# A change to a kernel

A Trainium2 kernel in raw Bass. Each change is traced through the code before it is run; then its result is given, and at the end why.

## The inputs

From the reference program:

~~~python
D_MODEL = 1024
BATCH = 1
SEQ = 1024
DEPTH = 1
DEC_BATCH = 8
DEC_SEQ = 4
PAST_LEN = 8192
PAGE_SIZE = 128
GROUP_DIM = 64
W_A = 6 * GROUP_DIM
W_B = 4 * GROUP_DIM
W_C = 6 * GROUP_DIM
D_MIX = W_A + W_B + W_C
D_IN = 2 * W_A + W_B + 3 * W_C
CONV_A_WIDTH = 31
CONV_A_HIST = CONV_A_WIDTH - 1
POOL_WINDOWS = (2, 4, 8, 16)
POOL_GROUP = W_B // len(POOL_WINDOWS)
POOL_HIST = max(POOL_WINDOWS) - 1
CONV_C_WIDTH = 3
CONV_C_HIST = CONV_C_WIDTH - 1
N_EXPERT_GROUPS = 4
EXPERTS_PER_GROUP = 4
N_EXPERTS = N_EXPERT_GROUPS * EXPERTS_PER_GROUP
TOP_K = 2
D_EXPERT = 512
LN_EPS = 1e-5
DEEPNORM_ALPHA = (2 * DEPTH) ** 0.25
DEEPNORM_BETA = (8 * DEPTH) ** -0.25
kernel_name = 'hybrid_conv_pool_shortconv_hiermoe_step'
_drawn_inputs = setup_inputs
def setup_inputs(seed: int = 0) -> dict:
    key = jax.random.key(seed)
    ks = jax.random.split(key, 32)
    f = jnp.float32
    nrm = lambda k, shape, s: jax.random.normal(k, shape, f) * s
    L = DEPTH
    return {
        'x_prompt': nrm(ks[0], (BATCH, SEQ, D_MODEL), 1.0),
        'x_sample': nrm(ks[1], (DEC_BATCH, DEC_SEQ, D_MODEL), 1.0),
        'state_conv_a': nrm(ks[2], (L, DEC_BATCH, CONV_A_HIST, W_A), 0.5),
        'state_pool_b': nrm(ks[3], (L, DEC_BATCH, POOL_HIST, W_B), 1.0),
        'state_conv_c': nrm(ks[4], (L, DEC_BATCH, CONV_C_HIST, W_C), 0.5),
        'w_in': nrm(ks[5], (L, D_MODEL, D_IN), D_MODEL ** -0.5),
        'b_in': nrm(ks[6], (L, D_IN), 0.02),
        'conv_a_w': nrm(ks[7], (L, CONV_A_WIDTH, W_A), CONV_A_WIDTH ** -0.5),
        'conv_a_b': nrm(ks[8], (L, W_A), 0.02),
        'ln_a_g': 1.0 + nrm(ks[9], (L, W_A), 0.02),
        'ln_a_b': nrm(ks[10], (L, W_A), 0.02),
        'w_pool': nrm(ks[11], (L, len(POOL_WINDOWS), POOL_GROUP, POOL_GROUP), POOL_GROUP ** -0.5),
        'pool_scale': 1.0 + nrm(ks[12], (L, W_B), 0.1),
        'conv_c_w': nrm(ks[13], (L, CONV_C_WIDTH, W_C), CONV_C_WIDTH ** -0.5),
        'w_out': nrm(ks[14], (L, D_MIX, D_MODEL), DEEPNORM_BETA * D_MIX ** -0.5),
        'b_out': nrm(ks[15], (L, D_MODEL), 0.02),
        'ln1_g': 1.0 + nrm(ks[16], (L, D_MODEL), 0.02),
        'ln1_b': nrm(ks[17], (L, D_MODEL), 0.02),
        'w_router_group': nrm(ks[18], (L, D_MODEL, N_EXPERT_GROUPS), D_MODEL ** -0.5),
        'b_router_group': nrm(ks[19], (L, N_EXPERT_GROUPS), 0.01),
        'w_router_expert': nrm(ks[20], (L, D_MODEL, N_EXPERTS), D_MODEL ** -0.5),
        'b_router_expert': nrm(ks[21], (L, N_EXPERTS), 0.01),
        'w_gate': nrm(ks[22], (L, N_EXPERTS, D_MODEL, D_EXPERT), D_MODEL ** -0.5),
        'w_up': nrm(ks[23], (L, N_EXPERTS, D_MODEL, D_EXPERT), D_MODEL ** -0.5),
        'w_down': nrm(ks[24], (L, N_EXPERTS, D_EXPERT, D_MODEL), DEEPNORM_BETA * D_EXPERT ** -0.5),
        'ln2_g': 1.0 + nrm(ks[25], (L, D_MODEL), 0.02),
        'ln2_b': nrm(ks[26], (L, D_MODEL), 0.02),
    }
def setup_inputs(seed=0):
    import zlib
    import numpy as np
    out = dict(_drawn_inputs(seed))
    spreads = {}
    factors = {'conv_a_b': 4.577,
     'ln_a_g': 20.035,
     'ln_a_b': 41.254,
     'b_out': 11.719,
     'b_router_group': 22.072,
     'b_router_expert': 20.41,
     'ln2_g': 21.992,
     'ln2_b': 21.958,
     'pool_scale': 3.786,
     'state_conv_c': 2.714}
    for name, (base, spread) in spreads.items():
        noise = np.random.default_rng([zlib.crc32(name.encode()), seed]).standard_normal(out[name].shape)
        drawn = base * np.exp(spread * noise) if base else spread * noise
        out[name] = __import__('jax').numpy.asarray(drawn.astype(out[name].dtype))
    for name, factor in factors.items():
        out[name] = (out[name] * factor).astype(out[name].dtype)
    return out
~~~

## The kernel

This version passes the check below. Parts that the changes do not touch are left out, as marked.

~~~python
from contextlib import ExitStack
import concourse.bass as bass
from concourse import mybir
F32 = mybir.dt.float32
F32R = mybir.dt.float32r
BF16 = mybir.dt.bfloat16
I32 = mybir.dt.int32
U32 = mybir.dt.uint32
ALU = mybir.AluOpType
ACT = mybir.ActivationFunctionType
AX = mybir.AxisListType.X
ds = bass.ds
P = 128
D = 1024
SEQ, DECB, DECT = 1024, 8, 4
NS = DECB * DECT
TOK = SEQ + NS
KD = D // P
NT = (TOK + P - 1) // P
GRP = TOK // 3
LASTP = SEQ - 2 * GRP
WA, WB, WC = 384, 256, 384
CA, CB, CC = WA // P, WB // P, WC // P
D_IN = 2 * WA + WB + 3 * WC
NCH = D_IN // P
TAPS, HA = 31, 30
HB = 15
HC = 2
NG, EPG = 4, 4
NE = NG * EPG
F = 512
KF = F // P
EPS = 1e-5
ALPHA = 2.0 ** 0.25
MAXT = (2 * TOK + NE * (P - 1)) // P
NTAB = MAXT + 2
YT = MAXT + 1
BLK_VAL, BLK_GATE, BLK_U, BLK_BG, BLK_CG, BLK_H = 0, CA, 2 * CA, 2 * CA + CB, 2 * CA + CB + CC, 2 * CA + CB + 2 * CC
ORDER = ([b for c in range(CA) for b in (BLK_VAL + c, BLK_GATE + c)] + [BLK_U, BLK_U + 1]
         + [b for c in range(CC) for b in (BLK_CG + c, BLK_H + c)] + [BLK_BG + c for c in range(CC)])
LA, LAS = HA + SEQ, HA + DECT
EXTA = CA * (LA + DECB * LAS)
LB, LBS = HB + SEQ, HB + DECT
LC, LCS = HC + SEQ, HC + DECT
OFF_B = 2 * 2 * D
OFF_C = OFF_B + CB * (LB + DECB * LBS)
OFF_STAGE = OFF_C + CC * (LC + DECB * LCS)
OFF_BC = 4 * 2 * D
RAWW = OFF_BC + 3 * D
class Tally:
    def __init__(self, sem):
        self.sem, self.n = sem, 0
    def __call__(self, ins, by=1):
        ins.then_inc(self.sem, by)
        self.n = self.n + by
        return self.n
def build(nc, x_prompt, x_sample, st_a, st_b, st_c, w_in, b_in, conv_a_w, conv_a_b, ln_a_g, ln_a_b,
          w_pool, pool_scale, conv_c_w, w_out, b_out, ln1_g, ln1_b, w_rg, b_rg, w_re, b_re,
          w_gate, w_up, w_down, ln2_g, ln2_b, y_p, y_s, na_p, na_s, nb_p, nb_s, nc_p, nc_s):
    x1_dram = nc.dram_tensor("x1_rows", (TOK, D), F32).ap()
    y_dram = nc.dram_tensor("expert_rows", (YT * P, D), F32).ap()
    xp, xs = x_prompt[0], x_sample.rearrange("b t d -> (b t) d")
    yp, ys = y_p[0], y_s.rearrange("b t d -> (b t) d")
    with ExitStack() as ctx:
        def sb(name, shape, dt):
            return ctx.enter_context(nc.sbuf_tensor(name, shape, dt))
        sems = {}
        def S(name):
            if name not in sems:
                sems[name] = ctx.enter_context(nc.semaphore(name))
            return sems[name]
        BIG = sb("BIG", [P, 2 * KD * TOK], F32R)
        WD = sb("WD", [P, 2 * KF * D], F32R)
        TH = sb("TH", [P, 3 * D], F32R)
        RAW = sb("RAW", [P, RAWW], F32)
        MIX = sb("MIX", [P, KD * TOK], F32)
        F2 = sb("F2", [P, 4 * TOK], F32)
        C = sb("C", [P, 912], F32)
        TRI = sb("TRI", [P, 2, P], BF16)
        NTI = sb("NTI", [P, 2 * NE + 1], I32)
        PS = ctx.enter_context(nc.psum_tensor("PS", [P, 8, 512], F32))
        col = [0]
        def const(n):
            a = col[0]
            col[0] += n
            assert col[0] <= 912
            return C[:, a:a + n]
# ... lines 88 to 94 left out
        def pcol(block):
            return pcB[:, block:block + 1] if isinstance(block, int) else pcB[:, ds(block, 1)]
        COL_CB, COL_G, COL_B, COL_PS, COL_CW = NCH, NCH + 3, NCH + 6, NCH + 9, NCH + 11
# ... lines 98 to 102 left out
        xe = TH[:, 0:2 * D].rearrange("p (s k m) -> p s k m", s=2, k=KD)
        he = TH[:, 2 * D:3 * D].rearrange("p (s k m) -> p s k m", s=2, k=KF)
        def ext(off, chunks, length, slen):
            a = RAW[:, off:off + chunks * length].rearrange("p (c t) -> p c t", c=chunks)
            o = off + chunks * length
            b = RAW[:, o:o + chunks * DECB * slen].rearrange("p (c b t) -> p c b t", c=chunks, b=DECB)
            return a, b
# ... lines 110 to 123 left out
        def mx(n):
            a = moff[0]
            moff[0] += n
            assert moff[0] <= KD * TOK
            return MIX[:, a:a + n]
        def bank(b, n=512, rows=P):
            return PS[0:rows, b, 0:n]
        def rows_of(i):
            return P if i < NT - 1 else TOK - (NT - 1) * P
        rc = rcnt.rearrange("p (c t) -> p c t", c=CB)
        L = wpool[:, 0:NT * 20].rearrange("p (i c) -> p i c", i=NT)
# ... lines 135 to 140 left out
        it = mx(NTAB)
# ... lines 142 to 146 left out
        OHB = mx(2 * NT * NE).rearrange("p (k i e) -> p k i e", k=2, i=NT)
# ... lines 148 to 164 left out
        xg, yrow, hid = F2[:, 0:D], F2[:, TOK:TOK + D], F2[:, 2 * TOK:2 * TOK + F]
# ... lines 166 to 177 left out
        PER_A, PER_B = P // LAS, P // LBS
# ... lines 179 to 183 left out
        jobs = ([(f"a{j}", "state_out_a", j + 1) for j in range(3)]
                + [(n, "state_out_bc", j + 2) for j, n in enumerate(("b01", "b2", "a3"))]
                + [(f"p{c}{g}", "pool_out", 3 * c + g + 1) for c in range(CB) for g in range(3)]
                + [(f"m{g}", "centred", 3 * (g + 1)) for g in range(3)]
                + [(n, "state_out_bc", j + 5) for j, n in enumerate(("c0", "c1"))]
                + [(f"v{g}", "stdev_a", g + 1) for g in range(3)])
        job_no = {name: j for j, (name, _, _) in enumerate(jobs)}
        MB = {name: 6 + j % 2 for j, (name, _, _) in enumerate(jobs)}
        def misc_ready(eng, name):
            eng.wait_ge(S("misc_done"), job_no[name] + 1)
        def taps(eng, c, n, w_of, bias, P_, S_, out, sem, base):
            for j in range(n):
                parts = [(out[:, ds(c, 1), h * 512:(h + 1) * 512],
                          P_[:, ds(c, 1), j + h * 512:j + (h + 1) * 512]) for h in range(2)]
                parts.append((out[:, ds(c, 1), SEQ:].rearrange("p a (b t) -> p (a b) t", b=DECB),
                              S_[:, ds(c, 1), :, j:j + DECT].rearrange("p a b t -> p (a b) t")))
                for h, (o, a) in enumerate(parts):
                    if j == 0 and bias is not None:
                        ins = eng.tensor_scalar(o, a, w_of(j), bias, ALU.mult, ALU.add)
                    elif j == 0:
                        ins = eng.tensor_scalar(o, a, w_of(j), None, ALU.mult)
                    else:
                        eng.wait_ge(sem, base + 3 * (j - 1) + h + 1)
                        ins = eng.scalar_tensor_tensor(o, a, w_of(j), o, ALU.mult, ALU.add)
                    ins.then_inc(sem, 1)
        N_U, N_C, N_BG = 2 * CA, 2 * CA + CB, 2 * CA + CB + 2 * CC
        LO_MOST, LO_REST = (0, 2, 3, 4), (1, 5)
        POOL_SCALES = (1, 4)
        DVE_SCALES = tuple(i for i in range(NT) if i not in POOL_SCALES)
        def lo_sem(u):
            return S("unit_lo_most" if u in LO_MOST else "unit_lo_rest")
        def wait_lo(eng, e, u):
            units = LO_MOST if u in LO_MOST else LO_REST
            eng.wait_ge(lo_sem(u), len(units) * e + units.index(u) + 1)
        def lo_unit(eng, e, u):
            h, l = unit_parts(u)
            eng.wait_ge(S("unit_hi"), 6 * e + u + 1)
            eng.tensor_tensor(l, unit_raw(u), h.bitcast(F32), ALU.subtract).then_inc(lo_sem(u), 1)
        def unit_parts(u):
            if u < 4:
                return wo[:, 0, 2 * u:2 * u + 2, :], wo[:, 1, 2 * u:2 * u + 2, :]
            return wd[:, 0, 2 * (u - 4):2 * (u - 3), :], wd[:, 1, 2 * (u - 4):2 * (u - 3), :]
        def unit_raw(u):
            return unit[u].rearrange("p (k n) -> p k n", k=2)
        def first_last(eng, e):
            return [eng.value_load(NTI[0:1, ds(e + h * NE, 1)], min_val=0, max_val=MAXT - 1) for h in range(2)]
        def expert_tiles(eng, tile):
            eng.wait_ge(S("counts_ready"), 3)
            def one(e, splits):
                first, last = first_last(eng, e)
                with eng.If(first < last):
                    with eng.Fori(first, last) as t:
                        tile(t, e, False)
                tile(last, e, splits)
            with eng.Fori(0, NE - 1) as e:
                one(e, True)
            one(NE - 1, False)
        def load_unit(sp, e, u):
            if u < 4:
                for h, w in enumerate((w_gate, w_up)):
                    src = w[0, ds(e, 1)].rearrange("a (p k) f -> p (a k) f", p=P)[:, 2 * u:2 * u + 2, :]
                    sp.dma_start(unit_raw(u)[:, :, h * F:(h + 1) * F], src).then_inc(S(f"unit_raw{u}"), 16)
            else:
                v = u - 4
                src = w_down[0, ds(e, 1), v * 2 * P:(v + 1) * 2 * P, :].rearrange("a (k p) n -> p (a k) n", p=P)
                sp.dma_start(unit_raw(u), src).then_inc(S(f"unit_raw{u}"), 16)
        def mix_lo(eng, i):
            M = rows_of(i)
            eng.wait_ge(S("mix_hi"), i + 1)
            eng.tensor_tensor(mhl[:, i % 2, 1, :, 0:M], mix[:, :, i * P:i * P + M],
                               mhl[:, i % 2, 0, :, 0:M].bitcast(F32), ALU.subtract).then_inc(S("mix_lo"), 1)
        def wo_lo(eng, u):
            eng.wait_ge(S("wo_hi"), u + 1)
            eng.tensor_tensor(unit_parts(u)[1], unit_raw(u), unit_parts(u)[0].bitcast(F32), ALU.subtract
                              ).then_inc(S("wo_lo"), 1)
        block = ctx.enter_context(nc.Block())
        @block.sync
        def _(sp):
            def load_x(i):
                sp.dma_start(xrow[i][0:rows_of(i)], xs if i == NT - 1 else xp[i * P:(i + 1) * P, :]
                             ).then_inc(S(f"x_rows{i}"), 16)
            def load_w(n, q, block_):
                src = w_in[0, :, ds(block_ * P, P)].rearrange("(k p) m -> p k m", p=P)
                sp.dma_start(wraw[q].rearrange("p (k m) -> p k m", k=KD), src).then_inc(S(f"win_raw{q}"), 16)
            load_w(0, 0, ORDER[0])
            for i in range(NT):
# ... lines 270 to 286 left out
            def win_pair(n, b0, b1):
                for q, b in enumerate((b0, b1)):
                    sp.wait_ge(S("win_lo"), n + q - 1)
                    load_w(n + q, q, b)
# ... lines 291 to 302 left out
            def load_wo(u):
                sp.dma_start(unit_raw(u), w_out[0, u * 2 * P:(u + 1) * 2 * P, :].rearrange("(k p) n -> p k n", p=P)
                             ).then_inc(S(f"wo_raw{u}"), 16)
            def load_t(i):
                sp.dma_start(trow[(i + 2) % 3][0:rows_of(i)], xs if i == NT - 1 else xp[i * P:(i + 1) * P, :]
                             ).then_inc(S(f"x_again{i % 3}"), 16)
# ... lines 309 to 336 left out
            for i in range(NT):
                sp.wait_ge(S("x1_ready"), i + 1)
                M = rows_of(i)
                sp.dma_start(x1_dram[i * P:i * P + M, :], trow[(i + 2) % 3][0:M]).then_inc(S("x1_stored"), 16)
                if i + 3 < NT:
                    sp.wait_ge(S("x1_stored"), 16 * (i + 1))
                    sp.wait_ge(S("x1_turned"), i + 1)
                    load_t(i + 3)
                if i == 0:
                    for u in range(4):
                        sp.wait_ge(S("wo_lo"), u + 1)
                        load_unit(sp, 0, u)
            sp.wait_ge(S("mix_lo"), NT)
            for u in (4, 5):
                load_unit(sp, 0, u)
            with sp.Fori(1, NE) as e:
                for u in range(6):
                    wait_lo(sp, e - 1, u)
                    load_unit(sp, e, u)
            sp.wait_ge(S("counts_ready"), 3)
            _first, last = first_last(sp, NE - 1)
            with sp.Fori(last + 1, YT) as t:
                sp.dma_start(y_dram[ds(t * P, P), :], x1_dram[0:P, :]).then_inc(S("rest_filled"), 16)
            for u in range(6):
                wait_lo(sp, NE - 1, u)
            for i in range(NT):
                M = rows_of(i)
                sp.dma_start(x1c[i][0:M], x1_dram[i * P:i * P + M, :]).then_inc(S(f"x1_back{i}"), 16)
            sp.dma_start(bc_g2, ln2_g[0:1, :].to_broadcast((P, D))).then_inc(S("ln2_rows"), 16)
            sp.dma_start(bc_b2, ln2_b[0:1, :].to_broadcast((P, D))).then_inc(S("ln2_rows"), 16)
            for i in range(NT):
                sp.wait_ge(S("out_ready"), i + 1)
                sp.dma_start(ys if i == NT - 1 else yp[i * P:(i + 1) * P, :], x1c[i][0:rows_of(i)]
                             ).then_inc(S("stored"), 16)
            sp.wait_ge(S("stored"), 16 * NT)
        @block.gpsimd
        def _(pool):
            own = Tally(S("pool_setup"))
            def then(ins):
                pool.wait_ge(own.sem, own(ins))
            own(pool.memset(ident, 0.0))
            own(pool.memset(ones, 1.0))
# ... lines 379 to 383 left out
            own(pool.iota(tpos, [[1, HB + 1]], base=1, channel_multiplier=0, allow_small_or_imprecise_dtypes=True))
            pool.wait_ge(own.sem, own.n)
            pool.affine_select(out=ident, in_=ident, compare_op=ALU.not_equal, fill=1.0, base=0,
                               pattern=[[-1, P]], channel_multiplier=1).then_inc(S("ident_ready"), 1)
            pool.affine_select(out=TRI[:, 0, :], in_=TRI[:, 0, :], compare_op=ALU.is_gt, fill=0.0, base=0,
                               pattern=[[1, P]], channel_multiplier=-1).then_inc(S("ident_ready"), 1)
            def win_lo(n, q):
                pool.wait_ge(S("win_hi"), n + 1)
                pool.tensor_tensor(win[:, q, 1], wraw[q].rearrange("p (k m) -> p k m", k=KD),
                                   win[:, q, 0].bitcast(F32), ALU.subtract).then_inc(S("win_lo"), 1)
            def gate_mul(m, n, P_, S_, c, hist):
                pool.wait_ge(S("projected"), n)
                pool.wait_ge(S("history_in"), 4)
                p_, s_ = P_[:, ds(c, 1), hist:hist + SEQ], S_[:, ds(c, 1), :, hist:hist + DECT]
                pool.tensor_tensor(p_, p_, gs[:, 0:SEQ].rearrange("p (a t) -> p a t", a=1), ALU.mult
                                   ).then_inc(S("gate_mul"), 1)
                pool.tensor_tensor(s_, s_, gs[:, SEQ:].rearrange("p (a b t) -> p a b t", a=1, b=DECB), ALU.mult
                                   ).then_inc(S("gate_mul"), 1)
# ... lines 402 to 419 left out
            def window_sum(c, i):
                lo, step = 2 ** (i + 1) - 1, 2 ** i
                a = bP[:, c] if i == 0 else t[(i - 1) % 2]
                b = bS[:, c] if i == 0 else u[(i - 1) % 2]
                if i > 0:
                    pool.wait_ge(sums.sem, sums.n)
                sums(pool.tensor_tensor(t[i % 2][:, lo:LB], a[:, lo:LB], a[:, lo - step:LB - step], ALU.add))
                sums(pool.tensor_tensor(u[i % 2][:, :, lo:LBS], b[:, :, lo:LBS], b[:, :, lo - step:LBS - step],
                                        ALU.add))
            def minus_token(c):
                pool.wait_ge(sums.sem, sums.n)
                m = mix[:, CA + c]
                for h in range(2):
# ... lines 433 to 438 left out
                pool.wait_ge(S("window_scaled"), c + 1)
                pool.tensor_tensor(m[:, 0:SEQ], m[:, 0:SEQ], bP[:, c, HB:], ALU.subtract).then_inc(S("pooled"), 1)
                ms = m[:, SEQ:].rearrange("p (b t) -> p b t", b=DECB)
                pool.tensor_tensor(ms, ms, bS[:, c, :, HB:], ALU.subtract).then_inc(S("pooled"), 1)
            def short_conv(c):
                o, p1, p2 = prods[c]
                pool.wait_ge(S("tap_products"), c + 1)
                pool.tensor_tensor(o, o, p1, ALU.add).then_inc(S("short_conv"), 1)
                pool.wait_ge(S("short_conv"), 2 * c + 1)
                pool.tensor_tensor(o, o, p2, ALU.add).then_inc(S("short_conv"), 1)
# ... lines 449 to 479 left out
            for i in range(NT - 1):
                M = rows_of(i)
                r = trow[(i + 2) % 3][0:M]
                if i + 2 < NT:
                    mix_lo(pool, i + 2)
                else:
                    pool.wait_ge(S("mix_lo"), NT)
                    for dst, n, base, step, mult in ((ig, P, 0, 1, 0), (it, NTAB, 0, 1, 0), (tokid[:, 0:NT], NT, 0, P, 0),
# ... lines 488 to 493 left out
                pool.tensor_tensor(r, r, bc_b1[0:M], ALU.add).then_inc(S("x1_ready"), 1)
            pool.memset(carrier[:, 0:1], 0.0).then_inc(S("y_free"), 1)
            pool.memset(carrier[:, 1:2], 0.0).then_inc(S("y_copied"), 1)
            def gather(t):
                pool.tensor_copy(idxc, table[:, ds(t, 1)]).then_inc(S("index_copied"), 1)
                pool.wait_ge(S("index_copied"), t + 1)
                pool.tensor_tensor(carrier[:, 0:1], epsc, epsc, ALU.add)
                pool.indirect_dma_start(xg, None, x1_dram, bass.IndirectOffsetOnAxis(ap=idxc, axis=0)
                                        ).then_inc(S("rows_in"), 16)
            for u in (0, 2, 3, 4, 5):
                if u == 5:
                    pool.wait_ge(S("unit_lo_rest"), 1)
                lo_unit(pool, 0, u)
            pool.wait_ge(S("table_ready"), 1)
            pool.wait_ge(S("x1_stored"), 16 * NT)
            gather(0)
            pool.wait_ge(S("xe_turned"), 1)
            gather(1)
            def tile(t, e, last):
                if last:
                    lo_unit(pool, e + 1, LO_REST[0])
                pool.wait_ge(S("xe_turned"), t + 2)
                gather(t + 2)
                pool.wait_ge(S("y_copied"), t + 2)
                pool.dma_start(y_dram[ds(t * P, P), :], yrow).then_inc(S("y_stored"), 16)
                if last:
                    lo_unit(pool, e + 1, LO_REST[1])
                pool.wait_ge(S("y_stored"), 16 * t + 16)
                pool.tensor_tensor(carrier[:, 1:2], epsc, epsc, ALU.add).then_inc(S("y_free"), 1)
# ... lines 523 to 527 left out
            pool.wait_ge(S("y_stored"), 16 * last + 16)
            pool.wait_ge(S("rows_in"), 16 * last + 48)
            pool.tensor_tensor(carrier[:, 2:3], epsc, epsc, ALU.add)
            def gather_y(i):
                M = rows_of(i)
                if i >= 4:
                    pool.wait_ge(S("y_summed"), i - 3)
                for c in range(2):
                    pool.indirect_dma_start(yg[2 * (i % 4) + c][0:M], None, y_dram,
                                            bass.IndirectOffsetOnAxis(ap=slot[0:M, c, i:i + 1], axis=0)
                                            ).then_inc(S(f"y_back{i % 4}"), 16)
# ... lines 539 to 541 left out
            for i in range(NT):
                M = rows_of(i)
# ... lines 544 to 554 left out
        def _(act):
            def win_hi(n, q):
                act.wait_ge(S(f"win_raw{q}"), 16 * ((n - q) // 2 + 1) if isinstance(n, int) else (n - q) * 8 + 16)
                act.activation(win[:, q, 0], wraw[q].rearrange("p (k m) -> p k m", k=KD), ACT.Copy
                               ).then_inc(S("win_hi"), 1)
            win_hi(0, 0)
            def x_hi(i, q, M):
                act.wait_ge(S("x_turned"), i + 1)
                for h in range(2):
                    act.activation(xT[:, 0, 4 * h:4 * h + 4, ds(i * P, M)],
                                   bank(2 * q + h).rearrange("p (k m) -> p k m", k=4)[:, :, 0:M], ACT.Copy
                                   ).then_inc(S("x_hi"), 1)
# ... lines 567 to 571 left out
            def evacuate(n, q, col_, func, dst_p, dst_s):
                act.wait_ge(S("multiplied"), n + 1)
                b = pcol(col_)
                for g in range(2):
                    act.activation(dst_p(g * GRP, GRP), bank(3 * q + g, GRP), func, bias=b)
                act.activation(dst_p(2 * GRP, LASTP), bank(3 * q + 2, LASTP), func, bias=b)
                act.activation(dst_s, bank(3 * q + 2, GRP)[:, LASTP:].rearrange("p (b t) -> p b t", b=DECB),
                               func, bias=b).then_inc(S("projected"), 1)
            def to_ext(n, q, col_, P_, S_, c, hist, func=ACT.Identity):
                evacuate(n, q, col_, func,
                         lambda a, m: P_[:, ds(c, 1), hist + a:hist + a + m].rearrange("p a t -> p (a t)"),
                         S_[:, ds(c, 1), :, hist:hist + DECT].rearrange("p a b t -> p (a b) t"))
            def to_gs(n, q, col_, func):
                evacuate(n, q, col_, func, lambda a, m: gs[:, a:a + m],
                         gs[:, SEQ:].rearrange("p (b t) -> p b t", b=DECB))
            act.wait_ge(S("vectors_ready"), 2)
            def gated(c):
                to_ext(2 * c, 0, BLK_VAL + c, aP, aS, c, HA)
                win_hi(2 * c + 2, 0)
                if not (isinstance(c, int) and c == 0):
                    act.wait_ge(S("gate_mul"), 2 * c)
                to_gs(2 * c + 1, 1, BLK_GATE + c, ACT.Sigmoid)
                win_hi(2 * c + 3, 1)
# ... lines 595 to 600 left out
            def window_scale(c):
                act.wait_ge(S("window_sums"), 4 if c == 0 else 12)
                m = mix[:, CA + c]
                for h in range(2):
                    r = slice(64 * h, 64 * h + 64)
                    w = winv[r, c:c + 1]
                    act.activation(m[r, HB + 1:SEQ], wsum_p[h][r, 2 * HB + 1:LB], ACT.Copy, scale=w)
                    mm = act.activation(m[r, SEQ:].rearrange("p (b t) -> p b t", b=DECB), wsum_s[h][r, :, HB:],
                                        ACT.Copy, scale=w)
                mm.then_inc(S("window_scaled"), 1)
            def tap_products(c):
                act.wait_ge(S("gate_mul"), 2 * (CA + c + 1))
                if c > 0:
                    act.wait_ge(S("short_conv"), 2 * c)
                for j in range(3):
                    w = pcol(COL_CW + j * CC + c)
                    act.activation(prods[c][j][:, 0:SEQ], cP[:, c, j:j + SEQ], ACT.Copy, scale=w)
                    mm = act.activation(prods[c][j][:, SEQ:].rearrange("p (b t) -> p b t", b=DECB),
                                        cS[:, c, :, j:j + DECT], ACT.Copy, scale=w)
                mm.then_inc(S("tap_products"), 1)
            act.wait_ge(S("rcnt_ready"), 1)
            window_scale(0)
            for c in range(CC):
# ... lines 624 to 631 left out
                if c == 1:
                    window_scale(1)
            def state_out(name, dst, rows, n, sem):
                misc_ready(act, name)
                act.activation(dst[0:rows], bank(MB[name], n, rows), ACT.Copy).then_inc(S(sem), 1)
            for j in range(3):
                state_out(f"a{j}", out_a[:, j, :], min(PER_A, DECB - PER_A * j) * LAS, WA, "state_out_a")
# ... lines 639 to 653 left out
            def square(g):
                act.wait_ge(S("centred"), 3 * (g + 1))
                if g > 0:
                    misc_ready(act, f"v{g - 1}")
                act.activation(squares, mix[:, 0:CA, g * GRP:(g + 1) * GRP], ACT.Square).then_inc(S("squared"), 1)
# ... lines 659 to 662 left out
            def deviation(g):
                misc_ready(act, f"v{g}")
                act.activation(stdev[g], bank(MB[f"v{g}"], GRP), ACT.Sqrt, bias=epsc, scale=1.0 / WA
                               ).then_inc(S("stdev_a"), 1)
# ... lines 667 to 673 left out
            def swish(g):
                for c in range(CA):
                    act.wait_ge(S("ln_a_norm"), 3 * g + c + 1)
                    m = mix[:, c, g * GRP:(g + 1) * GRP]
                    act.activation(m, m, ACT.Silu, bias=pcol(COL_B + c), scale=pcol(COL_G + c)
                                   ).then_inc(S("swished"), 1)
            def wo_hi(u):
                act.wait_ge(S("xT_used" if u < 3 else "multiplied"), u + 1 if u < 3 else NCH)
                act.wait_ge(S(f"wo_raw{u}"), 16)
                act.activation(unit_parts(u)[0], unit_raw(u), ACT.Copy).then_inc(S("wo_hi"), 1)
            def mix_hi(i):
                M = rows_of(i)
                act.activation(mhl[:, i % 2, 0, :, 0:M], mix[:, :, i * P:i * P + M], ACT.Copy).then_inc(S("mix_hi"), 1)
            swish(0)
            wo_hi(0)
# ... lines 689 to 698 left out
            def turn_copy(i):
                M = rows_of(i)
                act.wait_ge(S("x1_turned"), i + 1)
                act.wait_ge(S("routed"), i)
                act.activation(x1T[:, :, 0:M], PS[:, 4:6, :].rearrange("p b (k m) -> p (b k) m", k=4)[:, :, 0:M],
                               ACT.Copy).then_inc(S("x1T_ready"), 1)
            def hi_unit(e, u):
                h, _l = unit_parts(u)
                act.wait_ge(S(f"unit_raw{u}"), (32 if u < 4 else 16) * (e + 1))
                act.activation(h, unit_raw(u), ACT.Copy).then_inc(S("unit_hi"), 1)
            for i in range(NT):
                M = rows_of(i)
# ... lines 711 to 731 left out
            act.activation(g36[4], g36[3], ACT.Exp).then_inc(S("exps"), 1)
            act.wait_ge(S("logits_less"), 2)
            act.activation(g9[5], g9[4], ACT.Exp).then_inc(S("exps"), 1)
            for u in (4, 5):
                hi_unit(0, u)
            def xe_hi(t):
                act.wait_ge(S("xe_turned"), t + 1)
                act.activation(xe[:, 0], PS[:, 2:4, :].rearrange("p b (k m) -> p (b k) m", k=4), ACT.Copy
                               ).then_inc(S("xe_hi"), 1)
            xe_hi(0)
            def tile(t, e, last):
                act.wait_ge(S("first_half"), t + 1)
                act.activation(hid[:, 0:256], bank(0)[:, 0:256], ACT.Silu).then_inc(S("silu_done"), 1)
                act.wait_ge(S("hid_turned"), 2 * t + 1)
                act.activation(he[:, 0, 0:2, :], bank(4)[:, 0:256].rearrange("p (k m) -> p k m", k=2), ACT.Copy
                               ).then_inc(S("he_hi"), 1)
                if last:
                    for u in (0, 1):
                        act.wait_ge(S("unit_used"), 6 * t + u + 1)
                        hi_unit(e + 1, u)
                act.wait_ge(S("unit_used"), 6 * t + 4)
                act.activation(hid[:, 256:512], bank(1)[:, 0:256], ACT.Silu).then_inc(S("silu_done"), 1)
                xe_hi(t + 1)
                act.wait_ge(S("hid_turned"), 2 * t + 2)
                act.activation(he[:, 0, 2:4, :], bank(4)[:, 256:512].rearrange("p (k m) -> p k m", k=2), ACT.Copy
                               ).then_inc(S("he_hi"), 1)
                if last:
                    for u in (2, 3):
                        hi_unit(e + 1, u)
                act.wait_ge(S("unit_used"), 6 * t + 6)
                act.wait_ge(S("y_free"), t + 1)
                act.activation(yrow, PS[:, 5:7, :].rearrange("p b n -> p (b n)"), ACT.Copy).then_inc(S("y_copied"), 1)
                if last:
                    for u in (4, 5):
                        hi_unit(e + 1, u)
            expert_tiles(act, tile)
            def diagonals(i):
                for c in range(2):
                    act.activation(diag[:, i % 2, c], ident, ACT.Copy, scale=wgt[:, c, i:i + 1]
                                   ).then_inc(S("diag_made"), 1)
            diagonals(0)
            diagonals(1)
            for i in range(NT):
                M = rows_of(i)
                act.wait_ge(S(f"x1_back{i}"), 16)
                act.activation(x1c[i][0:M], x1c[i][0:M], ACT.Copy, scale=ALPHA).then_inc(S("x1_alpha"), 1)
            for i in range(NT):
                M = rows_of(i)
# ... lines 780 to 788 left out
        def _(dve):
            own = Tally(S("dve_setup"))
            for c in range(CB):
                for h in range(2):
                    w = 2.0 ** (2 * c + h + 1)
                    own(dve.memset(winv[64 * h:64 * h + 64, c:c + 1], 1.0 / w))
                    own(dve.memset(wmin[64 * h:64 * h + 64, c:c + 1], w))
            dve.wait_ge(own.sem, own.n)
            dve.wait_ge(S("ident_ready"), 2)
            for c in range(CB):
                own(dve.tensor_scalar(rc[:, c], tpos, wmin[:, c:c + 1], None, ALU.min))
            dve.wait_ge(own.sem, own.n)
            dve.reciprocal(rcnt, rcnt).then_inc(S("rcnt_ready"), 1)
            def x_lo(i, q, M):
                for h in range(2):
                    dve.wait_ge(S("x_hi"), 2 * i + h + 1)
                    dve.tensor_tensor(xT[:, 1, 4 * h:4 * h + 4, ds(i * P, M)],
                                      bank(2 * q + h).rearrange("p (k m) -> p k m", k=4)[:, :, 0:M],
                                      xT[:, 0, 4 * h:4 * h + 4, ds(i * P, M)].bitcast(F32), ALU.subtract
                                      ).then_inc(S("x_lo"), 1)
# ... lines 809 to 824 left out
            def conv_a(c):
                dve.wait_ge(S("gate_mul"), 2 * (c + 1))
                taps(dve, c, TAPS, lambda j: pcA[:, ds(j * CA + c, 1)], pcol(COL_CB + c), aP, aS, mix,
                     S("conv_taps"), 3 * TAPS * c)
# ... lines 829 to 836 left out
            def norm_a(g):
                dve.wait_ge(S("stdev_a"), g + 1)
                dve.reciprocal(stdev[g], stdev[g]).then_inc(S("rstd_a"), 1)
                dve.wait_ge(S("rstd_a"), g + 1)
                for c in range(CA):
                    m = mix[:, c, g * GRP:(g + 1) * GRP]
                    dve.tensor_tensor(m, m, stdev[g], ALU.mult).then_inc(S("ln_a_norm"), 1)
            def short_mul(c):
                dve.wait_ge(S("multiplied"), N_BG + c + 1)
                dve.wait_ge(S("short_conv"), 2 * (c + 1))
                for g in range(3):
                    m = mix[:, 5 + c, g * GRP:(g + 1) * GRP]
                    dve.scalar_tensor_tensor(m, bank(3 * (c % 2) + g, GRP), pcol(BLK_BG + c), m, ALU.add, ALU.mult
                                             ).then_inc(S("short_done"), 1)
# ... lines 851 to 861 left out
            dve.wait_ge(S("ln1_rows"), 48)
            def stats(i, r, sem):
                q, M = i % 2, rows_of(i)
                for h in range(2):
                    dve.bn_stats(bn[q][0:M, h], r[:, h * 512:(h + 1) * 512]).then_inc(S("bn_steps" + sem), 1)
                dve.wait_ge(S("bn_steps" + sem), 2 * (i + 1))
                dve.bn_aggr(mv[q][0:M], bn[q][0:M].rearrange("p h s -> p (h s)")).then_inc(S("stats" + sem), 1)
            def scales(i, sem):
                q, M = i % 2, rows_of(i)
                dve.wait_ge(S("stdev" + sem), i + 1)
                dve.reciprocal(rstd[q][0:M], sd[q][0:M]).then_inc(S("norm" + sem), 1)
                dve.wait_ge(S("norm" + sem), 2 * i + 1)
                dve.scalar_tensor_tensor(nmr[q][0:M], mv[q][0:M, 0:1], -1.0, rstd[q][0:M], ALU.mult, ALU.mult
                                         ).then_inc(S("norm" + sem), 1)
            def logits(i):
                M = rows_of(i)
                dve.wait_ge(S("routed"), i + 1)
                dve.tensor_tensor(L[0:M, i, :], bank(6, NG + NE, M), brt[0:M], ALU.add).then_inc(S("logits"), 1)
            for i in range(NT):
                M = rows_of(i)
# ... lines 882 to 890 left out
                if i >= 2:
                    dve.wait_ge(S("x1_normed"), i - 1)
                stats(i, r, "1")
                scales(i, "1")
                if i > 1:
                    logits(i - 2)
            dve.wait_ge(S("x1_normed"), NT)
            dve.wait_ge(S("x1_scaled"), NT - 1)
            dve.tensor_tensor(r, r, bc_g1[0:M], ALU.mult).then_inc(S("x1_scaled"), 1)
            dve.wait_ge(S("x1_scaled"), NT)
            dve.wait_ge(S("x1_ready"), NT - 1)
            dve.tensor_tensor(r, r, bc_b1[0:M], ALU.add).then_inc(S("x1_ready"), 1)
            lo_unit(dve, 0, 1)
            logits(NT - 2)
            logits(NT - 1)
            step = Tally(S("route_steps"))
            def do(ins):
                dve.wait_ge(step.sem, step(ins))
            def over(a, n):
                return a.rearrange("p (i o) -> p i o", o=1).to_broadcast((P, NT, n))
            def last4(a):
                return a.rearrange("p (o c) -> p o c", o=1).to_broadcast((P, NT, NG))
            dve.wait_ge(S("logits"), NT)
            dve.wait_ge(S("logits_cleared"), 1)
            dve.wait_ge(S("route_consts"), 5)
            G, E = L[:, :, 0:NG], L[:, :, NG:]
            def first_max(v, top, eq, ohv, m):
                do(dve.tensor_reduce(top, v, AX, ALU.max))
                do(dve.tensor_tensor(eq, v, over(top, NG), ALU.is_equal))
                do(dve.tensor_tensor(eq, eq, last4(dsc), ALU.mult))
                do(dve.tensor_reduce(m, eq, AX, ALU.max))
                do(dve.tensor_tensor(ohv, last4(dsc), over(m, NG), ALU.is_equal))
            gmax, gsum, gp, v1, dv, ex, v2, m9, w1, rs = g9
            eq, ohg, oh1, gd, ge, esel, oh2, esel2 = g36
            first_max(G, gmax, eq, ohg, m9)
            dve.tensor_tensor(gd, G, over(gmax, NG), ALU.subtract).then_inc(S("logits_less"), 1)
            do(dve.tensor_tensor(prod, E.rearrange("p i (g j) -> p i g j", g=NG),
                                 ohg.rearrange("p i (g o) -> p i g o", o=1).to_broadcast((P, NT, NG, EPG)), ALU.mult))
# ... lines 929 to 931 left out
            first_max(esel2, v2, eq, oh2, m9)
            dve.tensor_tensor(dv, v2, v1, ALU.subtract).then_inc(S("logits_less"), 1)
            for OH, oh in ((OH1, oh1), (OH2, oh2)):
                do(dve.tensor_tensor(OH, ohg.rearrange("p i (g o) -> p i g o", o=1).to_broadcast((P, NT, NG, EPG)),
# ... lines 936 to 983 left out
            do(dve.tensor_tensor(wgt[:, 0], rs, gp, ALU.mult))
            do(dve.tensor_tensor(wgt[:, 1], wgt[:, 0], ex, ALU.mult))
            dve.wait_ge(S("table_sum"), 1)
            do(dve.tensor_copy(tabf, bank(6, 2 * NTAB)))
            dve.tensor_tensor(table, tabf[:, 0:NTAB], tabf[:, NTAB:], ALU.add).then_inc(S("table_ready"), 1)
            def xe_lo(t):
                dve.wait_ge(S("xe_hi"), t + 1)
                dve.tensor_tensor(xe[:, 1], PS[:, 2:4, :].rearrange("p b (k m) -> p (b k) m", k=4),
                                  xe[:, 0].bitcast(F32), ALU.subtract).then_inc(S("xe_lo"), 1)
            xe_lo(0)
            def tile(t, e, last):
                def hidden(h):
                    dve.wait_ge(S("silu_done"), 2 * t + h + 1)
                    v = hid[:, h * 256:(h + 1) * 256]
                    dve.tensor_tensor(v, v, bank(h)[:, 256:512], ALU.mult).then_inc(S("hidden"), 1)
                def he_lo(h):
                    dve.wait_ge(S("he_hi"), 2 * t + h + 1)
                    dve.tensor_tensor(he[:, 1, 2 * h:2 * h + 2, :],
                                      bank(4)[:, h * 256:(h + 1) * 256].rearrange("p (k m) -> p k m", k=2),
                                      he[:, 0, 2 * h:2 * h + 2, :].bitcast(F32), ALU.subtract).then_inc(S("he_lo"), 1)
                hidden(0)
                he_lo(0)
                if last:
                    lo_unit(dve, e + 1, 0)
                hidden(1)
                he_lo(1)
                xe_lo(t + 1)
                if last:
                    for u in (2, 3, 4):
                        lo_unit(dve, e + 1, u)
            expert_tiles(dve, tile)
            dve.memset(carrier[:, 3:4], 0.0).then_inc(S("tiles_left"), 1)
            dve.wait_ge(S("ln2_rows"), 32)
            def finish(i):
                M = rows_of(i)
                dve.wait_ge(S("out_normed"), i + 1)
                dve.tensor_tensor(x1c[i][0:M], x1c[i][0:M], bc_g2[0:M], ALU.mult).then_inc(S("out_scaled"), 1)
            for i in range(NT):
                M = rows_of(i)
# ... lines 1023 to 1036 left out
        def _(pe):
            def turn(out, in_, n):
                return pe.transpose(out, in_, ident[0:n, 0:n])
            pe.wait_ge(S("ident_ready"), 2)
# ... lines 1041 to 1061 left out
            def turn_small():
                pe.wait_ge(S("vectors_in"), 16 * 7)
                turn(bank(4, TAPS * CA), vec_rows[0:TAPS * CA, 0, :], TAPS * CA).then_inc(S("small_turned"), 1)
                turn(bank(4)[:, P:P + 37], vec_rows[0:37, 1, :], 37).then_inc(S("small_turned"), 1)
                pe.wait_ge(S("states_in"), 16 * 4)
                for h in range(2):
# ... lines 1068 to 1085 left out
            def job(name):
                j = job_no[name]
                if j >= 2:
                    _n, s_, v = jobs[j - 2]
                    pe.wait_ge(S(s_), v)
                return bank(MB[name])
            def summed(name, src):
                o = job(name)
                for c in range(CA):
                    mm = pe.matmul(o[:, 0:GRP], ones, src(c), start=(c == 0), stop=(c == CA - 1))
                mm.then_inc(S("misc_done"), 1)
            def turn_rows(name, *srcs, chunks):
                o = job(name)
                for h, src in enumerate(srcs):
                    for c in range(chunks):
                        r = src(c)
                        mm = turn(o[0:r.shape[1], (h * chunks + c) * P:(h * chunks + c + 1) * P], r, P)
                mm.then_inc(S("misc_done"), 1)
            def sequences(S_, c, b0, n):
                return S_[:, c, b0:b0 + n, :].rearrange("p b t -> p (b t)")
            nb0 = min(PER_B, DECB)
            def state_a(j):
                return lambda: turn_rows(f"a{j}", lambda c: sequences(aS, c, PER_A * j, min(PER_A, DECB - PER_A * j)), chunks=CA)
            def state(name, chunks, *srcs):
                return lambda: turn_rows(name, *srcs, chunks=chunks)
            def pool_linear(c, g):
                return lambda: pe.matmul(job(f"p{c}{g}")[:, 0:GRP], wpool[:, c * P:(c + 1) * P],
                                         mix[:, CA + c, g * GRP:(g + 1) * GRP], start=True, stop=True
                                         ).then_inc(S("misc_done"), 1)
            def mean(g):
                def run():
                    pe.wait_ge(S("conv_taps"), 3 * TAPS * CA)
                    summed(f"m{g}", lambda c: mix[:, c, g * GRP:(g + 1) * GRP])
                return run
            def variance(g):
                def run():
                    pe.wait_ge(S("squared"), g + 1)
                    summed(f"v{g}", lambda c: squares[:, c])
                return run
# ... lines 1125 to 1142 left out
            def route(i):
                M = rows_of(i)
                pe.wait_ge(S("x1T_ready"), i + 1)
                pe.wait_ge(S("router_in"), 64)
                if i > 0:
                    pe.wait_ge(S("logits"), i)
                for c in range(KD):
                    mm = pe.matmul(bank(6, NG + NE, M), x1T[:, c, 0:M], wrt[:, c * 20:(c + 1) * 20],
                                   start=(c == 0), stop=(c == KD - 1))
                mm.then_inc(S("routed"), 1)
            def turn_x1(i):
                M = rows_of(i)
                pe.wait_ge(S("x1_ready"), i + 1)
                if i > 0:
                    pe.wait_ge(S("x1T_ready"), i)
                for c in range(KD):
                    mm = turn(bank(4 + c // 4)[:, (c % 4) * P:(c % 4) * P + M],
                              trow[(i + 2) % 3][0:M, c * P:(c + 1) * P], M)
                mm.then_inc(S("x1_turned"), 1)
            for i in range(NT):
                M = rows_of(i)
# ... lines 1164 to 1195 left out
            for c in range(2):
                pe.wait_ge(S("one_hot"), c + 1)
                for i in range(NT):
                    M = rows_of(i)
                    mm = pe.matmul(bank(6, 2 * NTAB), ohp[0:M, c, i], oht[0:M, c, i].rearrange("p h m -> p (h m)"),
                                   start=(c + i == 0), stop=(c == 1 and i == NT - 1))
            mm.then_inc(S("table_sum"), 1)
            def turn_xe(t):
                pe.wait_ge(S("rows_in"), 16 * t + 16)
                for c in range(KD):
                    mm = turn(bank(2 + c // 4)[:, (c % 4) * P:(c % 4 + 1) * P], xg[:, c:D:KD], P)
                mm.then_inc(S("xe_turned"), 1)
            def turn_hid(h):
                for c in (2 * h, 2 * h + 1):
                    mm = turn(bank(4)[:, c * P:(c + 1) * P], hid[:, c * P:(c + 1) * P], P)
                mm.then_inc(S("hid_turned"), 1)
            turn_xe(0)
            def tile(t, e, last):
                pe.wait_ge(S("xe_lo"), t + 1)
                for h in range(2):
                    for c in range(KD):
                        if h == 0 and c % 2 == 0:
                            wait_lo(pe, e, c // 2)
                        for xs_, ws in ((0, 0), (0, 1), (1, 0)):
                            w = wo[:, ws, c, :].rearrange("p (s f) -> p s f", s=2)[:, :, h * 256:(h + 1) * 256]
                            mm = pe.matmul(bank(h), xe[:, xs_, c, :], w, start=(c == 0 and xs_ + ws == 0),
                                           stop=(c == KD - 1 and xs_ == 1))
                        if h == 0 and c == KD - 1:
                            mm.then_inc(S("first_half"), 1)
                        if h == 1 and c % 2 == 1:
                            mm.then_inc(S("unit_used"), 1)
                        if h == 1 and c == 3:
                            pe.wait_ge(S("hidden"), 2 * t + 1)
                            turn_hid(0)
                turn_xe(t + 1)
                pe.wait_ge(S("he_lo"), 2 * t + 1)
                pe.wait_ge(S("y_copied"), t + 1)
                wait_lo(pe, e, 4)
                for c in range(KF):
                    for hs, ws in ((0, 0), (0, 1), (1, 0)):
                        for h in range(2):
                            mm = pe.matmul(bank(5 + h), he[:, hs, c, :], wd[:, ws, c, h * 512:(h + 1) * 512],
                                           start=(c == 0 and hs + ws == 0), stop=(c == KF - 1 and hs == 1))
                    if c % 2 == 1:
                        mm.then_inc(S("unit_used"), 1)
                    if c == 0:
                        pe.wait_ge(S("hidden"), 2 * t + 2)
                        turn_hid(1)
                    if c == 1:
                        pe.wait_ge(S("he_lo"), 2 * t + 2)
                        wait_lo(pe, e, 5)
            expert_tiles(pe, tile)
            pe.wait_ge(S("tiles_left"), 1)
            for i in range(NT):
                M = rows_of(i)
# ... lines 1251 to 1259 left out
_INS = ["x_prompt", "x_sample", "state_conv_a", "state_pool_b", "state_conv_c", "w_in", "b_in", "conv_a_w",
# ... lines 1261 to 1263 left out
_OUTS = [(1, SEQ, D), (DECB, DECT, D), (1, 1, HA, WA), (1, DECB, HA, WA), (1, 1, HB, WB), (1, DECB, HB, WB),
         (1, 1, HC, WC), (1, DECB, HC, WC)]
def kernel(**inputs):
# ... lines 1267 to 1272 left out
    for name in _INS:
        a = _np.ascontiguousarray(inputs[name])
        arrays[f"in_{name}"] = a
        args.append(nc.dram_tensor(f"in_{name}", a.shape, _mybir.dt.from_np(a.dtype), kind="ExternalInput").ap())
    for i, shape in enumerate(_OUTS):
        args.append(nc.dram_tensor(f"out_{i}", shape, _mybir.dt.float32, kind="ExternalOutput").ap())
# ... lines 1279 to 1282 left out
~~~

## The check

Each version is built for the chip and then run in the instruction-level simulator with its race detector on. The run must end, and the outputs must be finite and agree with the reference within bounds. A version can fail by a data race, a semaphore race, a deadlock, NaN or inf, wrong values, a read of memory that it has not written, or a refusal by the build. The simulator fills memory that was never written with NaN and refuses most reads of bytes that still belong to an earlier tile.

## Change 1, to the kernel above

~~~diff
--- before.py
+++ after.py
@@ -207,7 +207,7 @@
                         ins = eng.scalar_tensor_tensor(o, a, w_of(j), o, ALU.mult, ALU.add)
                     ins.then_inc(sem, 1)
         N_U, N_C, N_BG = 2 * CA, 2 * CA + CB, 2 * CA + CB + 2 * CC
-        LO_MOST, LO_REST = (0, 2, 3, 4), (1, 5)
+        LO_MOST, LO_REST = (0, 2, 4, 5), (1, 3)
         POOL_SCALES = (1, 4)
         DVE_SCALES = tuple(i for i in range(NT) if i not in POOL_SCALES)
         def lo_sem(u):
@@ -349,14 +349,18 @@
             sp.wait_ge(S("mix_lo"), NT)
             for u in (4, 5):
                 load_unit(sp, 0, u)
-            with sp.Fori(1, NE) as e:
+            def load_expert(e):
                 for u in range(6):
                     wait_lo(sp, e - 1, u)
                     load_unit(sp, e, u)
+            load_expert(1)
             sp.wait_ge(S("counts_ready"), 3)
+            sp.wait_ge(S("x1_stored"), 16 * NT)
             _first, last = first_last(sp, NE - 1)
             with sp.Fori(last + 1, YT) as t:
                 sp.dma_start(y_dram[ds(t * P, P), :], x1_dram[0:P, :]).then_inc(S("rest_filled"), 16)
+            with sp.Fori(2, NE) as e:
+                load_expert(e)
             for u in range(6):
                 wait_lo(sp, NE - 1, u)
             for i in range(NT):
@@ -500,13 +504,14 @@
                 pool.tensor_tensor(carrier[:, 0:1], epsc, epsc, ALU.add)
                 pool.indirect_dma_start(xg, None, x1_dram, bass.IndirectOffsetOnAxis(ap=idxc, axis=0)
                                         ).then_inc(S("rows_in"), 16)
-            for u in (0, 2, 3, 4, 5):
-                if u == 5:
+            for u in (0, 2, 3, 4):
+                if u == 3:
                     pool.wait_ge(S("unit_lo_rest"), 1)
                 lo_unit(pool, 0, u)
             pool.wait_ge(S("table_ready"), 1)
             pool.wait_ge(S("x1_stored"), 16 * NT)
             gather(0)
+            lo_unit(pool, 0, 5)
             pool.wait_ge(S("xe_turned"), 1)
             gather(1)
             def tile(t, e, last):
@@ -738,7 +743,10 @@
                 act.wait_ge(S("xe_turned"), t + 1)
                 act.activation(xe[:, 0], PS[:, 2:4, :].rearrange("p b (k m) -> p (b k) m", k=4), ACT.Copy
                                ).then_inc(S("xe_hi"), 1)
-            xe_hi(0)
+            for h, sem in enumerate(("half_turned", "xe_turned")):
+                act.wait_ge(S(sem), 1)
+                act.activation(xe[:, 0, 4 * h:4 * h + 4], bank(2 + h).rearrange("p (k m) -> p k m", k=4), ACT.Copy
+                               ).then_inc(S("half_hi" if h == 0 else "xe_hi"), 1)
             def tile(t, e, last):
                 act.wait_ge(S("first_half"), t + 1)
                 act.activation(hid[:, 0:256], bank(0)[:, 0:256], ACT.Silu).then_inc(S("silu_done"), 1)
@@ -897,11 +905,11 @@
             dve.wait_ge(S("x1_normed"), NT)
             dve.wait_ge(S("x1_scaled"), NT - 1)
             dve.tensor_tensor(r, r, bc_g1[0:M], ALU.mult).then_inc(S("x1_scaled"), 1)
+            logits(NT - 2)
             dve.wait_ge(S("x1_scaled"), NT)
             dve.wait_ge(S("x1_ready"), NT - 1)
             dve.tensor_tensor(r, r, bc_b1[0:M], ALU.add).then_inc(S("x1_ready"), 1)
             lo_unit(dve, 0, 1)
-            logits(NT - 2)
             logits(NT - 1)
             step = Tally(S("route_steps"))
             def do(ins):
@@ -990,7 +998,11 @@
                 dve.wait_ge(S("xe_hi"), t + 1)
                 dve.tensor_tensor(xe[:, 1], PS[:, 2:4, :].rearrange("p b (k m) -> p (b k) m", k=4),
                                   xe[:, 0].bitcast(F32), ALU.subtract).then_inc(S("xe_lo"), 1)
-            xe_lo(0)
+            for h, sem in enumerate(("half_hi", "xe_hi")):
+                dve.wait_ge(S(sem), 1)
+                ins = dve.tensor_tensor(xe[:, 1, 4 * h:4 * h + 4], bank(2 + h).rearrange("p (k m) -> p k m", k=4),
+                                        xe[:, 0, 4 * h:4 * h + 4].bitcast(F32), ALU.subtract)
+            ins.then_inc(S("xe_lo"), 1)
             def tile(t, e, last):
                 def hidden(h):
                     dve.wait_ge(S("silu_done"), 2 * t + h + 1)
@@ -1009,7 +1021,7 @@
                 he_lo(1)
                 xe_lo(t + 1)
                 if last:
-                    for u in (2, 3, 4):
+                    for u in (2, 4, 5):
                         lo_unit(dve, e + 1, u)
             expert_tiles(dve, tile)
             dve.memset(carrier[:, 3:4], 0.0).then_inc(S("tiles_left"), 1)
@@ -1209,7 +1221,12 @@
                 for c in (2 * h, 2 * h + 1):
                     mm = turn(bank(4)[:, c * P:(c + 1) * P], hid[:, c * P:(c + 1) * P], P)
                 mm.then_inc(S("hid_turned"), 1)
-            turn_xe(0)
+            pe.wait_ge(S("rows_in"), 16)
+            for c in range(KD):
+                mm = turn(bank(2 + c // 4)[:, (c % 4) * P:(c % 4 + 1) * P], xg[:, c:D:KD], P)
+                if c == KD // 2 - 1:
+                    mm.then_inc(S("half_turned"), 1)
+            mm.then_inc(S("xe_turned"), 1)
             def tile(t, e, last):
                 pe.wait_ge(S("xe_lo"), t + 1)
                 for h in range(2):
~~~

### Trace

1. The hunks in order.
   - `LO_MOST` becomes (0,2,4,5) and `LO_REST` becomes (1,3), which renumbers `unit_lo_most` and `unit_lo_rest`.
   - SP: expert 1 is loaded first, then the `y_dram` fill, then experts 2 to 15. A wait on `x1_stored` is added.
   - Pool: first-expert units run 0,2,3,4, then `gather(0)`, then 5.
   - ACT: the first `xe_hi` is split over banks 2 and 3, with `half_turned` and `half_hi` new.
   - DVE: `logits(NT-2)` moves before the last `x1_ready` increment.
   - DVE: the first `xe_lo` is split.
   - DVE: each later expert takes 2,4,5 after unit 0.
   - PE: the first `turn_xe` is written out, with `half_turned` at c=3.

2. Numbering of the units. `wait_lo` uses `len(units) * e + units.index(u) + 1`. For e=0, most is 0→1, 2→2, 4→3, 5→4, and rest is 1→1, 3→2. Pool issues 0,2,4,5 in that order. DVE issues unit 1, and Pool's `if u == 3` waits for rest 1 first. For e=1, DVE makes 5,6,7,8 on most, while Pool's `LO_REST[0]` and `LO_REST[1]` make 3,4 on rest. For e=15, most ends at 64 and rest at 32. Every unit is produced once, so the counts agree.

3. Do the new assignments block in a last tile? ACT makes hi 2 and 3 before `y_copied`, and hi 4 and 5 after it. Pool reaches unit 3 after its wait for `y_copied`, so hi 3 exists. DVE reaches 4 and 5 after `xe_lo(t+1)`. ACT needs only `unit_used` 6t+6 and `y_free` t+1 there, neither of which needs those DVE units. No cycle closes.

4. SP order. `load_expert(1)` waits for most 4, which Pool supplies after `table_ready`, `x1_stored` and `gather(0)`. SP has already issued all `x1_stored` DMAs, so that wait can end. The fill writes tiles last+1 to 32 (YT=33), while tile stores write only up to `last`, so their bytes are disjoint. Its source rows are complete because `S("x1_stored"), 16 * NT` is 144, the total. The loop `Fori(2, NE)` supplies experts 2 to 15, so none is lost or repeated. The fill's consumer wait is not printed; its increments keep their name and number.

5. Split of xe. PE finishes bank 2 at c=3 and increments `half_turned`. ACT reads bank 2 while PE writes bank 3. The Trainium skill's PSUM page limits collisions to one bank and quadrant, and these are different banks. DVE waits for `half_hi` before bank 2 and for `xe_hi` before bank 3, where ACT has finished. Each 4-chunk view is 512 fp32, one whole bank. DVE's first piece has no increment, but the second follows it on a strict FIFO queue and carries `xe_lo`. Both halves of xe are written before PE's `xe_lo` wait. At t=1 the old functions expect `xe_turned`, `xe_hi` and `xe_lo` at 2, and the new prologue leaves each at 1.

6. Moved logits. `logits(7)` waits for `routed` 8. `turn_x1(7)` needs `x1_ready` 8, which Pool's trips i=0 to 7 supply without DVE's last increment. If PE were to run `turn_x1(8)` before `route(7)`, the move would form a cycle, because `turn_x1(8)` needs the increment now behind `logits(7)`. The PE lines that fix this order are left out, so the question stays open and is not counted as a finding. L row 7 and bank 6 are otherwise handled as before.

7. Delayed unit 5. Is most=4 still only Pool's unit 5? Before the change, every first-expert lo unit stood ahead of `gather(0)`. PE's first tile needs `rows_in` 16, so DVE's expert-1 work came after all of them. Now `lo_unit(pool, 0, 5)` stands after that gather. The next incrementer of `unit_lo_most` is DVE's `lo_unit(dve, e + 1, 0)` with e=0.

8. Follow that DVE instruction when expert 0 has one tile, so t=0 is its last.
   - It waits for `unit_hi` 7, from ACT's `hi_unit(1, 0)`.
   - ACT needs `unit_used` 1 and `unit_raw0` 64.
   - `unit_used` 1 comes from PE at h=1, c=1. By then PE has waited for `xe_lo` 1 and units 0 to 3, meaning most 2 and rest 2.
   - `unit_raw0` 64 comes from SP after `wait_lo(sp, 0, 0)`, most 1.
   - DVE's `hidden(0)` and `he_lo(0)` need `first_half` and `hid_turned` 1, both from the same part of PE's tile.
   
   None of these reaches Pool's unit 5. `gather(1)`, which follows unit 5, is first needed at `turn_xe(1)`, later in PE's tile and not needed for DVE's unit 0.

9. Consequence. After Pool's unit 4, most is 3. Either Pool's unit 5 or DVE's expert-1 unit 0 can make it 4. PE's `wait_lo(pe, e, 5)` and SP's wait before reloading unit 5 both ask for 4. Either can then pass before Pool has written `wd[:, 1, 2:4]` or finished reading the raw unit. In time Pool's 2048-element subtraction should finish much earlier, about 4.5 µs by the GPSIMD page of the Trainium skill. Values would therefore likely be right, but elapsed time is not an ordering.

10. With two tiles for expert 0, tile 0 is not last. PE's wait for most 4 then precedes DVE's tile-1 work, because DVE's increment is issued only in the last tile, and the ordering closes. The mean load is 2112/16 = 132 pairs, just above 128. Router biases near 0.2 move it either way, so one or two tiles are nearly equally likely.

11. Weighing. Renumbering, fill and split halves close. The moved logits depend on unprinted PE order. The one traced fault is two unordered increments of `unit_lo_most`, conditional on expert 0 holding at most 128 pairs. That makes a semaphore race the leading forecast, with passing close behind. If it passes, the riskiest access is unit 5's late write, closed by `wait_lo(pe, e, 5)` in a non-last tile 0.

Verdict before the run: it fails with a semaphore race (chance of passing: 46 in 100).

### Result

The version failed with a semaphore race.

~~~text
SemaphoreRace: DVE (I-3433) increments semaphore 142:unit_lo_most from 4 to 5 and is not ordered after SP (I-252)'s wait for it >= 4, which can be met by Pool (I-609) (incremented it to 4) and also by this update: on hardware the wait may pass after either.
~~~

## Trying a fix

Steps 7 to 9 found this. Pool (I-609), `lo_unit(pool, 0, 5)`, makes `unit_lo_most` 4; DVE (I-3433), expert 1's unit 0, makes it 5, unordered. SP (I-252) waits for 4. DVE must wait for Pool's count; its prologue serves every tile count and keeps unit 5 delayed.

~~~diff
--- before.py
+++ after.py
@@ -1004,4 +1004,5 @@
                                         xe[:, 0, 4 * h:4 * h + 4].bitcast(F32), ALU.subtract)
             ins.then_inc(S("xe_lo"), 1)
+            dve.wait_ge(S("unit_lo_most"), len(LO_MOST))
             def tile(t, e, last):
                 def hidden(h):
~~~

DVE makes no increment of `unit_lo_most` before this wait, so only Pool's four can meet it, and every later DVE increment follows them. Pool's unit 5 needs `table_ready`, `x1_stored` and `unit_hi` 6, none of which needs DVE past the wait, so no cycle forms. The failed run got past the moved logits. What remains is a hidden second fault in the moved fill or the unprinted lines. Chance of passing: 88 in 100.

The patched version passed the check.

The run confirms the cure in the simulator; the patched version was not run on a chip. The new wait closes the order and keeps every part of the change. It also holds DVE's `hidden(0)` and `he_lo(0)` behind Pool's unit 5, an overlap given up that the fault did not require. The forecast's list for unit 5 is incomplete: Pool also passes `pool.wait_ge(S("unit_lo_rest"), 1)`, which DVE's earlier unit 1 supplies. No run tested the fill or the split halves alone.

## Why change 1 failed

An increment that a wait did not count, but that can also meet it, must be ordered after that wait or after the increments it counted; the message applies this rule. Before the change, Pool's four increments stood before `gather(0)`, and unit 5 raised `unit_lo_rest`, whose next increment was Pool's own. By the code, a chip could be harmed if Pool ran late (not run): SP could overwrite `unit_raw(5)` before Pool reads it.

The trace in hindsight. Steps 7 to 9 decided it.

Step 9 is false where it says that PE's `wait_lo(pe, e, 5)` can pass before Pool has written `wd[:, 1, 2:4]`. PE first runs `turn_xe(t + 1)`, which at t=0 waits for `rows_in` 32, and in `gather(1)` Pool issues that DMA only after its wait for `index_copied` 2, an increment of its own copy that follows its unit 5. Of the two waits, only SP's is exposed.

Step 3 is false in "ACT needs only `unit_used` 6t+6 and `y_free` t+1 there": `hi_unit(e+1, u)` also waits for `unit_raw4` and `unit_raw5` at 16 * (e+2), so SP's waits belong in that cycle test.

Step 10's even odds for one or two tiles were a guess; the reported race fits one tile. Step 6 left open a question that rested on left-out PE lines. The patched version keeps the moved `logits(NT - 2)`, the split halves and the early fill, and its pass settles those doubts in the simulator only.

To carry over. When work is moved past a gather that releases other engines, and its completion shares a counting semaphore with them, check that the next increment by another engine is ordered after the moved one or after every wait that counts the moved one, including when the expert has a single tile.
